# Adaptive-norm transformer block: two attention branches and gated feed-forward

A Trainium2 kernel in raw Bass, and a series of changes to it. Each change is traced through the code, then its result is given.

DVE multiplies streamed `w_ada` tiles by `c_act` and accumulates them in the two halves of `acc`; for all but the last two of the twelve pieces, PE sums each half over partitions into `tb`, and ACT copies the result into `mods` or `gate1`. For the large products SP streams weight slots into a ring of four, ACT makes the high part with `high`, DVE the low part with `low`, and PE runs three matmuls per product. Attention heads pass through the three banks of `zb` while projection slots accumulate in `gemm` (those of `kvA` in `zb`), in the order that `ORDER`, `END` and `START` lay down at build time. All ordering between engines is by hand-counted semaphores: `tb_full` and `tb_empty` count fills and releases of `tb`, `ada_used` counts modulation tiles, and `hi_made`, `lo_made` and `slot_used` count weight slots.

## The inputs

The reference program's inputs, by name, type and shape:

~~~text
x: float32 [1, 256, 2048]
c: float32 [1, 2048]
w_ada: float32 [1, 2048, 12288]
b_ada: float32 [1, 12288]
g_mix: float32 [1, 2048]
w_in: float32 [1, 2048, 4352]
b_in: float32 [1, 4352]
rel_bias: float32 [32, 16]
sinks: float32 [1, 16]
g_out_a: float32 [1, 1024]
g_out_b: float32 [1, 1024]
w_o: float32 [1, 2048, 2048]
b_o: float32 [1, 2048]
g_ffn: float32 [1, 2048]
w_gate: float32 [1, 2048, 5632]
w_up: float32 [1, 2048, 5632]
w_down: float32 [1, 5632, 2048]
g_final: float32 [2048]
~~~

## The kernel

This version passes the check below. Parts that the changes do not touch are left out, as marked.

~~~python
from contextlib import ExitStack
import math
import numpy as np
import concourse.bass as bass
from concourse import mybir
F32 = mybir.dt.float32
F32R = mybir.dt.float32r
BF16 = mybir.dt.bfloat16
ALU = mybir.AluOpType
ACT = mybir.ActivationFunctionType
P = 128
D = 2048
TOK = 256
NBLK = TOK // P
KC = D // P
FF = 5632
FC = FF // P
HEADS = 16
DH = 64
EPS = 1e-6
VECS = 89
SCALE = DH ** -0.5
NEG = -1e30
BUCKETS, MAX_DISTANCE, CHUNK = 32, 128, 64
REL = 2 * P + P - 1
QA, KA, VA, QS, KS, VS = 0, 1024, 1152, 1280, 2304, 3328
N = 512
HALF = 1024
GROUPS_IN = [("kvA", KA, "kv", 4), ("qA0", QA, "T", 8), ("qA1", QA + N, "T", 8),
             ("kS0", KS, "T", 8), ("qS0", QS, "T", 8), ("vS0", VS, "N", 8),
             ("kS1", KS + N, "T", 8), ("qS1", QS + N, "T", 8), ("vS1", VS + N, "N", 8)]
IN_SLOTS = sum(g[3] for g in GROUPS_IN)
OUT_SLOTS = 2 * 4 * 4
MAIN = IN_SLOTS + OUT_SLOTS
EARLY = 10
SUM2_AFTER = 5
ORDER = ([(0, 0), (0, 1)] + [(g, s) for g in (1, 2) for s in range(4)]
         + [(1, 4), (0, 2), (2, 4), (0, 3), (1, 5), (1, 6), (1, 7), (2, 5), (2, 6), (2, 7)]
         + [(g, s) for g in range(3, len(GROUPS_IN)) for s in range(GROUPS_IN[g][3])]
         + [(len(GROUPS_IN) + n, s) for n in range(OUT_SLOTS // 4) for s in range(4)])
END = [max(t for t in range(MAIN) if ORDER[t][0] == g) + 1 for g in range(len(GROUPS_IN) + OUT_SLOTS // 4)]
RING = 4
AHEAD = 3
F_ITERS = FF // N
F_SLOTS = 16
DOWN_BASE = MAIN + F_ITERS * F_SLOTS
DOWN_SLOTS = FC // 2
ADA_RING1 = 8
ADA_RING = 2
PIECE = (0, 2, 1, 3) + tuple(range(4, 12))
ADA_ITERS = 8
Z = 3
START = [17 + 2 * n for n in range(24)] + [65, 67, 69, 71, 72, 74, 76, 77]
STEP2, STEP3 = 3, 5
def heads_at(slot, lag):
    return [n for n in range(2 * HEADS) if START[n] + lag == slot]
def group_at(slot):
    g, s = ORDER[slot]
    return g, s, GROUPS_IN[g][3] if g < len(GROUPS_IN) else 4
def ended_in(slot, kinds):
    return [g for g, group in enumerate(GROUPS_IN) if END[g] == slot + 1 and group[2] in kinds]
def ada_tiles(slot):
    double = (10, 12, 14, 16, 20, 24, 27, 30, 36, 40, 44, 50)
    n = slot - EARLY + sum(d < slot for d in double)
    return [k for k in range(n, n + 1 + (slot in double)) if k < 6 * KC]
T_JOBS = ([(22, "gate1", 0), (23, "gate1", 1), (37, "gate1", 2), (38, "gate1", 3), (53, "col", 6)]
          + [(56 + j, "oA", j) for j in range(4)]
          + [(70, "oB", 0), (72, "col", 7), (74, "oB", 1), (77, "oB", 2), (83, "oB", 3), (85, "col", 8), (96, "col", 9)])
T0 = 6
def t_jobs_after(slot):
    return [(i, kind, j) for i, (at, kind, j) in enumerate(T_JOBS) if at == slot]
def fills_until(kind, index):
    return T0 + next(i for i, job in enumerate(T_JOBS) if job[1:] == (kind, index)) + 1
OA_DONE_SLOT = 53
OB_DONE_SLOT = 83
MEAN_LAG, INV_LAG, REFINE_LAG = 2, 3, 4
BO_LOAD_SLOT = 62
BO_AT = {64: 0, 66: 1, 68: 2, 70: 3}
SCALE2_SLOT = 98
X2_AT = {91: [0, 1], 95: [2, 3], 99: [4, 5]}
def build(nc, x, c, w_ada, b_ada, g_mix, w_in, b_in, rel_bias, sinks, g_out_a, g_out_b, w_o, b_o,
# ... lines 82 to 86 left out
    def over_partitions(row_ap):
        return row_ap.partition_broadcast(P)
    with ExitStack() as ctx:
        def sb(name, shape, dt=F32, stack=ctx):
            return stack.enter_context(nc.sbuf_tensor(name, shape, dt))
        def sem(name):
            return ctx.enter_context(nc.semaphore(name))
# ... lines 94 to 165 left out
            causal = gated[:, 2 * P:3 * P]
            vecs = gated[:, 3 * P:4 * P]
            junk = bias[:, 12:16, :].rearrange("p h j -> p (h j)")
        hid_hi = sb("hid_hi", [P, FC, TOK], F32R)
        hid_lo = sb("hid_lo", [P, FC, TOK], F32R)
        table_d = nc.dram_tensor("table_d", [HEADS, REL + 1], F32, kind="Internal")
        gemm = ctx.enter_context(nc.psum_tensor("gemm", [P, 4, N], F32))
        zb = ctx.enter_context(nc.psum_tensor("zb", [P, Z, N], F32))
        tb = ctx.enter_context(nc.psum_tensor("tb", [P, N], F32))
        c_in = sem("c_in")
        vecs_in = sem("vecs_in")
        const_in = sem("const_in")
        x_in = sem("x_in")
        vb_in = sem("vb_in")
        raw_in = [sem(f"raw_in{i}") for i in range(RING)]
        ada1_in = [sem(f"ada1_in{i}") for i in range(ADA_RING1)]
        ada_in = [sem(f"ada_in{i}") for i in range(ADA_RING)]
        hi_made = sem("hi_made")
        lo_made = sem("lo_made")
# ... lines 185 to 226 left out
        chained = sem("chained")
        gate_free = sem("gate_free")
        up_free = sem("up_free")
        hid_high = sem("hid_high")
        stage_free = sem("stage_free")
        gate2_made = sem("gate2_made")
        gate2_kept = sem("gate2_kept")
        down_free = sem("down_free")
        norm_made = sem("norm_made")
        x2_scaled = sem("x2_scaled")
        fin1_made = sem("fin1_made")
        gfin_in = sem("gfin_in")
        fin_made = sem("fin_made")
        stored = sem("stored")
        N_IN = len(GROUPS_IN)
        V_IN = [g for g, s in enumerate(GROUPS_IN) if s[2] == "N"]
        A_IN = [g for g, s in enumerate(GROUPS_IN) if s[2] == "T"]
        PAIRS_X, PAIRS_O = KC // 2, 4
        PART_A, PART_B, PART_2 = PAIRS_X, PAIRS_X + PAIRS_O, PAIRS_X + 2 * PAIRS_O
        ACT_MAIN = len(A_IN) + 1
        DVE_MAIN = len(V_IN) + 1 + 8
        def wait_banks(eng, g):
            if g == 0:
                eng.wait_ge(zb_empty, PAIRS_X + HEADS // 2)
            if g < 3:
                return
            o = g - 2
            if o < N_IN and GROUPS_IN[o][2] != "N":
                eng.wait_ge(act_evicted, sum(1 for k in range(o + 1) if GROUPS_IN[k][2] != "N"))
            if o >= N_IN or GROUPS_IN[o][2] != "T":
                eng.wait_ge(dve_evicted, sum(1 for k in range(o + 1) if k >= N_IN or GROUPS_IN[k][2] != "T"))
        def banks(g):
            return 2 * (g % 2)
        block = ctx.enter_context(nc.Block())
        @block.sync
        def _(sp):
            def load_first(k):
                q, kc = divmod(k, KC)
                sp.dma_start(ada1[:, k % ADA_RING1, :], w_ada[:, kc, PIECE[q] * HALF:(PIECE[q] + 1) * HALF]
                             ).then_inc(ada1_in[k % ADA_RING1], 16)
            sp.dma_start(ident[:], ident_c).then_inc(c_in, 16)
            rows = lambda v: v.rearrange("l (r p) -> (l r) p", p=P)
            sp.dma_start(vecs[0:KC, :], rows(c)).then_inc(c_in, 16)
            for k in range(3):
                load_first(k)
            row = KC
            for src in (rows(g_mix), rows(g_ffn), rows(g_out_a), rows(g_out_b),
                        rows(b_in[:, QS:QS + 1024]), rows(b_in[:, KS:KS + 1024]), rows(b_in[:, QA:QA + 1024]),
                        rows(b_in[:, KA:KA + P])):
                sp.dma_start(vecs[row:row + src.shape[0], :], src).then_inc(vecs_in, 16)
                row += src.shape[0]
            for k in range(3, ADA_RING1):
                load_first(k)
            for dst, src in ((tri[:], tri_c), (causal, causal_c), (flip[:], flip_c), (band[:], band_c),
                             (onehot[:], onehot_c), (rel_sb[:], rel_bias)):
                sp.dma_start(dst, src).then_inc(const_in, 16)
            for b in range(NBLK):
                sp.dma_start(resid[:, b, :], x_d[:, b, :]).then_inc(x_in, 16)
            def load_raw(t):
                g, s, _ = group_at(t)
                if t >= RING:
# ... lines 288 to 296 left out
                else:
                    half, n = divmod(g - N_IN, 4)
                    src = w_o[:, 8 * half + 2 * s:8 * half + 2 * s + 2, n * N:(n + 1) * N]
                    dst = raw[:, r, :].rearrange("p (k n) -> p k n", k=2)
                sp.dma_start(dst, src).then_inc(raw_in[r], 16)
            def load_ada(k):
                q, kc = 4 + k // KC, k % KC
                if k >= ADA_RING:
                    sp.wait_ge(ada_used, 64 + k - ADA_RING + 1)
                sp.dma_start(ada[:, k % ADA_RING, :], w_ada[:, kc, q * HALF:(q + 1) * HALF]
                             ).then_inc(ada_in[k % ADA_RING], 16)
            between = {24: range(RING), 41: [4], 42: [5], 43: [6], 46: [7], 49: [8], 51: [9], 53: [10], 55: [11], 57: [12]}
            for k in range(ADA_RING1, 4 * KC):
                sp.wait_ge(ada_used, k - ADA_RING1 + 1)
                load_first(k)
                for t in between.get(k, []):
                    load_raw(t)
            sp.dma_start(bvS[:], over_partitions(b_in[0, VS:VS + 1024])).then_inc(vb_in, 16)
            sp.dma_start(bvA[:], over_partitions(b_in[0, VA:VA + P])).then_inc(vb_in, 16)
            sp.dma_start(sink[:], over_partitions(sinks[0, :])).then_inc(vb_in, 16)
            for t in range(EARLY + AHEAD, EARLY + RING + AHEAD):
# ... lines 318 to 320 left out
            for t in range(EARLY, MAIN):
# ... lines 322 to 326 left out
                if t == BO_LOAD_SLOT:
                    sp.wait_ge(tb_full, fills_until("oA", 3))
                    sp.wait_ge(ssq_made, 4)
                    sp.dma_start(bo[:], over_partitions(b_o[0, :])).then_inc(bo_in, 16)
            def gate_up(first, end, half):
                with sp.Fori(0, end - first) as i:
                    for k in range(F_SLOTS):
# ... lines 334 to 338 left out
                        if half is not None and k % 4 == 0:
                            j = k // 4
                            sp.wait_ge(ada_used, i * 4 + (160 + KC * half + j - ADA_RING + 1))
                            sp.dma_start(ada[:, j % ADA_RING, :],
                                         w_ada[:, bass.ds(i * 4 + j, 1), (10 + half) * HALF:(11 + half) * HALF]
# ... lines 344 to 358 left out
            sp.wait_ge(fin_made, 3)
            sp.dma_start(out_d[:, 0, 3 * N:4 * N], fin[:, 0, 3 * N:4 * N]).then_inc(stored, 16)
            sp.wait_ge(stored, 16 * 3)
        @block.gpsimd
        def _(pool):
            nc.gpsimd.memset(ones[:], 1.0).then_inc(fills_made, 1)
            nc.gpsimd.memset(negones[:], -1.0).then_inc(fills_made, 1)
            for q in range(12):
                if 2 <= q < 6:
                    pool.wait_ge(tb_full, q + 1)
                elif q >= 6:
                    pool.wait_ge(tb_full, fills_until(*{4: ("gate1", 1), 5: ("gate1", 3)}.get(q - 2, ("col", q - 2))))
                nc.gpsimd.memset(acc[:, q % 2, :], 0.0).then_inc(acc_clear, 1)
                pool.wait_ge(acc_clear, q + 1)
                pool.dma_start(acc[0:1, q % 2, :], b_ada[:, PIECE[q] * HALF:(PIECE[q] + 1) * HALF]).then_inc(acc_seed, 16)
                pool.wait_ge(acc_seed, 16 * (q + 1))
            pool.wait_ge(slot_used, DOWN_BASE)
            pool.dma_start(gfin[:], over_partitions(g_final)).then_inc(gfin_in, 16)
        @block.tensor
        def _(pe):
            mm, tr = nc.tensor.matmul, nc.tensor.transpose
            pe.wait_ge(c_in, 16 * 2)
            tr(tb[:, 0:KC], vecs[0:KC, :], ident[0:KC, 0:KC]).then_inc(tb_full, 1)
            pe.wait_ge(vecs_in, 16 * 8)
            pe.wait_ge(tb_empty, 1)
            tr(tb[:, 0:VECS], vecs[0:VECS, :], ident[0:VECS, 0:VECS]).then_inc(tb_full, 1)
            pe.wait_ge(const_in, 16 * 6)
            mm(zb[0:HEADS, 0, 0:REL + 1], rel_sb[:], onehot[:], start=True, stop=True).then_inc(zb_full, 1)
            for j in range(PAIRS_X):
                if j == 0:
                    pe.wait_ge(diag_made, 2)
                    pe.wait_ge(x_in, 32)
                if j >= 2:
                    pe.wait_ge(zb_empty, j - 1)
# ... lines 393 to 400 left out
            for j in range(HEADS // 2):
                pe.wait_ge(zb_empty, PAIRS_X + j - 1)
                bank = (1 + PAIRS_X + j) % Z
                mm(zb[:, bank, :], flip[:], table_rows[:, 2 * j:2 * j + 2, :], start=True, stop=False)
                mm(zb[:, bank, :], ident_bf[:], band_bf[:].unsqueeze(1).broadcast_to([P, 2, 2 * P]),
                   start=False, stop=True).then_inc(zb_full, 1)
            def sum_cols(q):
                for n in range(8):
                    last = mm(tb[:, n:n + 1], acc[:, q % 2, n * P:(n + 1) * P], ones[:, 0:1],
                              start=True, stop=True, skip_group_check=True)
                return last
            pe.wait_ge(fills_made, 2)
            def first_sum(q):
                pe.wait_ge(ada_used, (q + 1) * KC)
                pe.wait_ge(tb_empty, q + 2)
                sum_cols(q).then_inc(tb_full, 1)
            for q in range(2):
                first_sum(q)
            def tokens_out(g, r, kcs, first, last_kc, hi, lo, width=N, base=0, wbase=0, wstep=N):
                for j, kc in enumerate(kcs):
                    for b in range(NBLK):
                        o = gemm[:, banks(g) + b, 0:width] if width == N else zb[:, 2, b * width:(b + 1) * width]
                        a_hi, a_lo = hi[:, kc, b * P:(b + 1) * P], lo[:, kc, b * P:(b + 1) * P]
                        h = w_hi[:, r, wbase + j * wstep:wbase + j * wstep + width]
                        l = w_lo[:, r, wbase + j * wstep:wbase + j * wstep + width]
                        st = first and j == 0 and (width == N or b == 0)
                        mm(o, a_hi, h, start=st, stop=False, skip_group_check=True)
                        mm(o, a_lo, h, start=False, stop=False, skip_group_check=True)
                        end = mm(o, a_hi, l, start=False, stop=(last_kc and j == len(kcs) - 1), skip_group_check=True)
                return end
            def columns_out(g, r, kcs, first, last_kc, hi, lo, ntiles=4, wstep=N):
                for j, kc in enumerate(kcs):
                    for n in range(ntiles):
                        o = (zb[:, 1, 0:TOK] if ntiles == 1 else
                             gemm[:, banks(g) + n // 2, (n % 2) * TOK:(n % 2 + 1) * TOK])
                        h = w_hi[:, r, j * wstep + n * P:j * wstep + (n + 1) * P]
                        l = w_lo[:, r, j * wstep + n * P:j * wstep + (n + 1) * P]
                        st = first and j == 0 and n % 2 == 0
                        mm(o, h, hi[:, kc, :], start=st, stop=False, skip_group_check=True)
                        mm(o, h, lo[:, kc, :], start=False, stop=False, skip_group_check=True)
                        end = mm(o, l, hi[:, kc, :], start=False, stop=(last_kc and j == len(kcs) - 1), skip_group_check=True)
                return end
# ... lines 443 to 526 left out
            def t_job(i, kind, j):
                pe.wait_ge(tb_empty, T0 + i)
                if kind == "gate1":
                    q = 4 + j // 2
                    pe.wait_ge(ada_used, (q + 1) * KC)
                    last = mm(tb[:], ones[:], acc[:, q % 2, (j % 2) * N:(j % 2 + 1) * N], start=True, stop=True)
                elif kind == "col":
                    pe.wait_ge(ada_used, (j + 1) * KC)
                    last = sum_cols(j)
                else:
# ... lines 537 to 541 left out
                    for cc in range(2):
                        for b in range(NBLK):
                            last = tr(tb[:, cc * TOK + b * P:cc * TOK + (b + 1) * P],
                                      o[:, b, (2 * j + cc) * P:(2 * j + cc + 1) * P], ident[:])
                last.then_inc(tb_full, 1)
            def x2_transposed(j):
                pe.wait_ge(dve_evicted, DVE_MAIN - 3 + j // 2)
                if j < Z:
                    pe.wait_ge(kept, 2 * HEADS)
                else:
                    pe.wait_ge(zb_empty, PAIRS_X + 8 + j - Z + 1)
                for cc in range(2):
                    for b in range(NBLK):
                        last = tr(zb[:, j % Z, cc * TOK + b * P:cc * TOK + (b + 1) * P],
                                  resid[:, b, (2 * j + cc) * P:(2 * j + cc + 1) * P], ident[:])
                last.then_inc(zb_full, 1)
# ... lines 558 to 576 left out
            pe.wait_ge(diag_made, 4)
            pe.wait_ge(zb_empty, PAIRS_X + 8 + PAIRS_X)
            mm(zb[:, 0, 0:TOK], ones[:], gated[:, 0:TOK], start=True, stop=True).then_inc(zb_full, 1)
            with pe.Fori(0, F_ITERS) as i:
                for k in range(F_SLOTS):
# ... lines 582 to 589 left out
                    columns_out(k // 8, k % RING, range(2 * s, 2 * s + 2), s == 0, s == 7, act_hi, act_lo
                                ).then_inc(slot_used, 1)
            pe.wait_ge(ada_used, 12 * KC)
            pe.wait_ge(tb_empty, T0 + len(T_JOBS))
            for j in range(4):
                mm(zb[:, j, :] if j < Z else tb[:], ones[:], acc[:, j // 2, (j % 2) * N:(j % 2 + 1) * N],
# ... lines 596 to 599 left out
                    g, ss = divmod(s, DOWN_SLOTS)
                    if ss == 0:
                        pe.wait_ge(down_free, i * 4 + (2 * g + 2))
                    pe.wait_ge(lo_made, i * (2 * DOWN_SLOTS) + (DOWN_BASE + s + 1))
                    tokens_out(g, s % RING, range(2 * ss, 2 * ss + 2), ss == 0, ss == DOWN_SLOTS - 1, hid_hi, hid_lo
                               ).then_inc(slot_used, 1)
        @block.scalar
        def _(act):
            A = nc.scalar.activation
            nc.scalar.preload_act_table(ACT.Silu)
            act.sem_inc(gate_free, 1)
            act.wait_ge(tb_full, 1)
            A(c_act[:], tb[:, 0:KC], ACT.Silu).then_inc(c_made, 1)
            nc.scalar.preload_act_table_set("natural_log_exp_and_others")
            act.wait_ge(c_made, 1)
            act.sem_inc(tb_empty, 1)
            act.wait_ge(tb_full, 2)
            A(cols[:, KC:VECS], tb[:, KC:VECS], ACT.Copy).then_inc(cols_made, 1)
            act.wait_ge(cols_made, 1)
            act.sem_inc(tb_empty, 1)
            A(qbias[:, 0:8], cols[:, 64:72], ACT.Copy, scale=SCALE).then_inc(c_made, 1)
            A(qbias[:, 8:16], cols[:, 80:88], ACT.Copy, scale=SCALE).then_inc(c_made, 1)
            act.wait_ge(zb_full, 1)
            A(yT[0:HEADS, 0:2, :].rearrange("p a b -> p (a b)")[:, 0:REL + 1], zb[0:HEADS, 0, 0:REL + 1],
              ACT.Copy).then_inc(table_kept, 1)
            act.wait_ge(table_kept, 1)
            act.dma_start(table_d.ap(), yT[0:HEADS, 0:2, :].rearrange("p a b -> p (a b)")[:, 0:REL + 1]).then_inc(table_out, 16)
            act.wait_ge(table_out, 16)
            act.dma_start(table_rows[:], bass.AP(table_d, 0, [[1, P], [REL + 1, HEADS], [1, 2 * P]])).then_inc(rows_in, 16)
            def first_inv_rms(n):
                v, y = stat[:, 6 * n:6 * n + 2], stat[:, 6 * n + 2:6 * n + 4]
                act.wait_ge(mean_made, n + 1)
                A(y, v, ACT.Ln).then_inc(lns_made, 1)
                act.wait_ge(lns_made, n + 1)
                A(y, y, ACT.Exp, scale=-0.5).then_inc(inv_made, 1)
# ... lines 635 to 639 left out
            for j in range(PAIRS_X):
                act.wait_ge(zb_full, 2 + j)
                A(yT[:, 2 * j:2 * j + 2, :], zb[:, (1 + j) % Z, :].rearrange("p (a b) -> p a b", a=2),
                  ACT.Copy).then_inc(zb_empty, 1)
            for j in range(HEADS // 2):
                act.wait_ge(zb_full, 2 + PAIRS_X + j)
                A(bias[:, 2 * j:2 * j + 2, :], zb[:, (1 + PAIRS_X + j) % Z, :].rearrange("p (a b) -> p a b", a=2),
                  ACT.Copy).then_inc(zb_empty, 1)
            def first_take(q):
                act.wait_ge(tb_full, 3 + q)
                piece, half = divmod(PIECE[q], 2)
                A(mods[:, piece, half * 8:(half + 1) * 8], tb[:, 0:8], ACT.Copy).then_inc(tb_empty, 1)
            first_take(0)
            def split_pair(j, pair, src, scale, shift, hi, release=None):
                if j >= 2:
                    act.wait_ge(part_lo, j - 1)
                for cc in range(2):
                    k = 2 * pair + cc
                    A(stage[:, j % 2, cc * TOK:(cc + 1) * TOK], src(cc), ACT.Identity, scale=scale[:, k:k + 1],
                      bias=0.0 if shift is None else shift[:, k:k + 1]).then_inc(part_full, 1)
                act.wait_ge(part_full, 2 * j + 2)
                if release is not None:
                    act.sem_inc(release, 1)
                A(hi[:, 2 * pair:2 * pair + 2, :], stage[:, j % 2, :].rearrange("p (a b) -> p a b", a=2),
                  ACT.Copy).then_inc(part_hi, 1)
            def high(r, loaded, used):
                act.wait_ge(raw_in[r], loaded)
                if used is not None:
                    act.wait_ge(slot_used, used)
                A(w_hi[:, r, :], raw[:, r, :], ACT.Copy).then_inc(hi_made, 1)
            def high_main(t):
                high(t % RING, 16 * (t // RING + 1), t - RING + 1 if t >= RING else None)
            for t in range(RING):
                high_main(t)
            first_take(1)
            act.wait_ge(scale_made, 1)
            for j in range(PAIRS_X // 2):
                split_pair(j, j, lambda cc: yT[:, 2 * j + cc, :], scale1, mods[:, 0, :], act_hi)
            for t in range(RING, EARLY + AHEAD):
                high_main(t)
                if t == SUM2_AFTER + RING:
                    first_take(2)
            first_take(3)
            act.wait_ge(scale_made, 2)
            for j in range(PAIRS_X // 2, PAIRS_X):
                split_pair(j, j, lambda cc: yT[:, 2 * j + cc, :], scale1, mods[:, 0, :], act_hi)
            def evict(g):
# ... lines 687 to 689 left out
                if kind == "kv":
                    A(kA[0:DH, 0, :], zb[0:DH, 1, 0:TOK], ACT.Identity, bias=cols[0:DH, 88:89])
                    A(kA[DH:P, 1, :], zb[DH:P, 1, 0:TOK], ACT.Identity, bias=cols[DH:P, 88:89]).then_inc(act_evicted, 1)
                    act.wait_ge(act_evicted, 1)
                    act.dma_start(kA[DH:P, 0, :], kA[0:DH, 0, :]).then_inc(kA_in, 16)
# ... lines 695 to 707 left out
            def softmax_exp(n):
                act.wait_ge(shifted, n + 1)
                pr = prob[:, n % Z, :]
                A(pr[:, 0:P], pr[:, 0:P], ACT.Exp, bias=negmax[:, n, 0:1], accum_out=den[:, n, 0:1])
                A(pr[:, P:3 * P], pr[:, P:3 * P], ACT.Exp, bias=negmax[:, n, 1:2],
                  accum_out=den[:, n, 1:2]).then_inc(exped, 1)
            def softplus(n):
                pr = prob[:, n % Z, :]
                act.wait_ge(scored, n + 1)
                A(pr, zb[:, n % Z, 0:3 * P], ACT.Abs).then_inc(absed, 1)
                act.wait_ge(absed, n - HEADS + 1)
                A(pr, pr, ACT.Exp, scale=-1.0).then_inc(exped, 1)
                act.wait_ge(exped, n + 1)
                A(pr, pr, ACT.Ln, bias=1.0).then_inc(logged, 1)
            def keep(n):
                act.wait_ge(valued, n + 1)
                o, h = (oA, n) if n < HEADS else (oB, n - HEADS)
                A(o[:, :, h, :], zb[:, n % Z, 3 * P:4 * P].rearrange("p (b d) -> p b d", b=NBLK), ACT.Copy).then_inc(kept, 1)
            def weights_out(n):
                act.wait_ge(second, n + 1)
                A(probT[:, n % Z, :], zb[:, n % Z, 0:3 * P], ACT.Copy if n < HEADS else ACT.Exp).then_inc(probs, 1)
            def t_take(i, kind, j):
                act.wait_ge(tb_full, T0 + i + 1)
                if kind == "gate1":
                    A(gate1[:, j * N:(j + 1) * N], tb[:], ACT.Copy).then_inc(tb_empty, 1)
                elif kind == "col":
                    A(mods[:, j // 2, (j % 2) * 8:(j % 2 + 1) * 8], tb[:, 0:8], ACT.Copy).then_inc(tb_empty, 1)
                else:
                    base, g0, hi = (PART_A, 48, oTa_hi) if kind == "oA" else (PART_B, 56, oTb_hi)
                    if kind == "oB" and j == 0:
                        act.wait_ge(slot_used, IN_SLOTS)
                    split_pair(base + j, j, lambda cc: tb[:, cc * TOK:(cc + 1) * TOK], cols[:, g0:g0 + 8], None, hi, tb_empty)
            sums = 2
            def squares(row, b, src, col=0, out=junk):
                nonlocal sums
                act.wait_ge(ssq_made, sums)
                sums += 1
                A(out[:, 0:src.shape[1]], src, ACT.Square,
                  accum_out=ssq[:, row, b, col:col + 1]).then_inc(ssq_made, 1)
            def x2_take(j):
                act.wait_ge(zb_full, 2 + PAIRS_X + HEADS // 2 + j)
                A(yT[:, 2 * j:2 * j + 2, :], zb[:, j % Z, :].rearrange("p (a b) -> p a b", a=2), ACT.Copy).then_inc(zb_empty, 1)
            def x2_squares(n):
                act.wait_ge(dve_evicted, DVE_MAIN - 3 + n)
                for b in range(NBLK):
                    squares(3, b, resid[:, b, n * N:(n + 1) * N], n, probT[:].rearrange("p z j -> p (z j)"))
# ... lines 754 to 793 left out
            with act.Fori(0, F_ITERS) as i:
                for k in range(F_SLOTS):
                    t = MAIN + k + AHEAD
                    high(t % RING, i * (4 * F_SLOTS) + 16 * (t // RING + 1), i * F_SLOTS + (t - RING + 1))
                    if k == 7:
                        act.wait_ge(slot_used, i * F_SLOTS + (MAIN + 8))
                        act.wait_ge(stage_free, i + 1)
                        A(stage[:], gemm[:, 0:2, :], ACT.Silu).then_inc(gate_free, 1)
                act.wait_ge(up_free, i + 2)
                A(hid_hi[:, bass.ds(i * 4, 4), :], stage[:].rearrange("p a (b t) -> p (a b) t", b=2),
                  ACT.Copy).then_inc(hid_high, 1)
            for j in range(4):
                act.wait_ge(gate2_made, 4)
# ... lines 807 to 822 left out
            act.wait_ge(norm_made, 1)
            A(fin[:, 1, 0:3 * N], fin[:, 1, 0:3 * N], ACT.Copy, scale=stat[:, 25:26]).then_inc(fin1_made, 1)
        @block.vector
        def _(dve):
            V = nc.vector
            links = 0
            norms = 0
            def link(ins):
                nonlocal links
                links += 1
                ins.then_inc(chained, 1)
                dve.wait_ge(chained, links)
            def mean_square(s, sums, width):
                V.tensor_scalar(stat[:, s:s + 2], sums, 1.0 / width, EPS, ALU.mult, ALU.add).then_inc(mean_made, 1)
            def refine(s):
                nonlocal norms
                norms += 1
                v, y, t = (stat[:, s + 2 * j:s + 2 * j + 2] for j in range(3))
                dve.wait_ge(inv_made, norms)
                link(V.scalar_tensor_tensor(t, y, -0.5, y, ALU.mult, ALU.mult))
                link(V.tensor_tensor(t, t, v, ALU.mult))
                link(V.scalar_tensor_tensor(v, t, 1.5, y, ALU.add, ALU.mult))
            def inv_rms(s, sums, width):
                mean_square(s, sums, width)
                refine(s)
            dve.sem_inc(up_free, 1)
            dve.sem_inc(stage_free, 1)
            dve.sem_inc(down_free, 4)
            dve.wait_ge(c_made, 1)
            def add_tile(q, kc, w, first_wait, before):
                if kc == 0:
                    dve.wait_ge(acc_seed, first_wait)
                else:
                    dve.wait_ge(ada_used, before)
                V.scalar_tensor_tensor(acc[:, q % 2, :], w, c_act[:, kc:kc + 1], acc[:, q % 2, :],
                                       ALU.mult, ALU.add).then_inc(ada_used, 1)
            for k in range(KC):
                dve.wait_ge(ada1_in[k % ADA_RING1], 16 * (k // ADA_RING1 + 1))
                add_tile(0, k, ada1[:, k % ADA_RING1, :], 16, k)
            dve.wait_ge(const_in, 16 * 6)
            V.tensor_copy(ident_bf[:], ident[:]).then_inc(cast_made, 1)
            V.tensor_copy(causal_bf[:], causal).then_inc(cast_made, 1)
            V.tensor_copy(band_bf[:], band[:]).then_inc(cast_made, 1)
            dve.wait_ge(ssq_made, 2)
            inv_rms(0, ssq[:, 0, :, 0], D)
            for b in range(NBLK):
                V.tensor_scalar(diag[:, b, :], ident[:], stat[:, b:b + 1], None, ALU.mult).then_inc(diag_made, 1)
            def low(r, made, used):
                dve.wait_ge(hi_made, made)
                if used is not None:
                    dve.wait_ge(slot_used, used)
                V.tensor_tensor(w_lo[:, r, :], raw[:, r, :], w_hi[:, r, :].bitcast(F32), ALU.subtract).then_inc(lo_made, 1)
            def low_pair(j, pair, hi, lo):
                dve.wait_ge(part_hi, j + 1)
                V.tensor_tensor(lo[:, 2 * pair:2 * pair + 2, :], stage[:, j % 2, :].rearrange("p (a b) -> p a b", a=2),
                                hi[:, 2 * pair:2 * pair + 2, :].bitcast(F32), ALU.subtract).then_inc(part_lo, 1)
            def low_main(t):
                low(t % RING, t + 1, t - RING + 1 if t >= RING else None)
            def scale_first(h):
                dve.wait_ge(tb_empty, 4 + 2 * h)
                V.scalar_tensor_tensor(scale1[:, 8 * h:8 * h + 8], mods[:, 1, 8 * h:8 * h + 8], 1.0,
                                       cols[:, 16 + 8 * h:24 + 8 * h], ALU.add, ALU.mult).then_inc(scale_made, 1)
            low_at = {26: 0, 28: 1, 30: 2, 37: 3, 41: 4, 43: 5, 45: 6, 47: 7, 49: 8, 51: 9, 54: 10, 56: 11, 58: 12}
            for k in range(KC, 4 * KC):
                dve.wait_ge(ada1_in[k % ADA_RING1], 16 * (k // ADA_RING1 + 1))
                q = k // KC
                add_tile(q, k % KC, ada1[:, k % ADA_RING1, :], 16 * (q + 1), k)
                if k == 2 * KC:
                    scale_first(0)
                j = k - 2 * KC - 1
                if 0 <= j < PAIRS_X // 2:
                    low_pair(j, j, act_hi, act_lo)
                if k in low_at:
                    low_main(low_at[k])
            scale_first(1)
            for j in range(PAIRS_X // 2, PAIRS_X):
                low_pair(j, j, act_hi, act_lo)
            dve.wait_ge(vb_in, 48)
            def evict(g):
                dve.wait_ge(slot_used, END[g])
                for b in range(NBLK):
                    if g == 0:
                        last = V.tensor_tensor(vA[:, b, :], zb[:, 2, b * P:(b + 1) * P], bvA[:], ALU.add)
                    else:
                        dst, col = (vS0, 0) if g == 5 else (vS1, N)
                        last = V.tensor_tensor(dst[:, b, :], gemm[:, banks(g) + b, :], bvS[:, col:col + N], ALU.add)
                last.then_inc(dve_evicted, 1)
            def add_output(g):
                n = (g - N_IN) % 4
                dve.wait_ge(slot_used, END[g])
                s = 6 if g < N_IN + 4 else 12
                for b in range(NBLK):
                    link(V.scalar_tensor_tensor(gated[:], gemm[:, banks(g) + b, :], stat[:, s + b:s + b + 1],
                                                gate1[:, n * N:(n + 1) * N], ALU.mult, ALU.mult))
                    rs = resid[:, b, n * N:(n + 1) * N]
                    link(V.tensor_tensor(rs, rs, gated[:], ALU.add))
                dve.sem_inc(dve_evicted, 1)
            def shift(n):
                dve.wait_ge(scored, n + 1)
                z, pr = zb[:, n % Z, :], prob[:, n % Z, :]
                V.tensor_tensor_reduce(pr[:, 0:P], z[:, 0:P], bias[:, n, P:2 * P], 1.0, sink[:, n:n + 1],
                                       ALU.add, ALU.max, rowmax[:, n, 0:1])
                V.tensor_tensor_reduce(pr[:, P:3 * P], z[:, P:3 * P], bias[:, n, :], 1.0, sink[:, n:n + 1],
                                       ALU.add, ALU.max, rowmax[:, n, 1:2]).then_inc(maxed, 1)
                dve.wait_ge(maxed, n + 1)
                V.tensor_scalar(negmax[:, n, :], rowmax[:, n, :], -1.0, None, ALU.mult).then_inc(shifted, 1)
            def softplus_end(n):
                dve.wait_ge(logged, n - HEADS + 1)
                pr = prob[:, n % Z, :]
                V.scalar_tensor_tensor(pr, zb[:, n % Z, 0:3 * P], 0.0, pr, ALU.max, ALU.add).then_inc(broken, 1)
            for u in range(EARLY, MAIN):
                low_main(u + AHEAD)
# ... lines 935 to 942 left out
                if u == OA_DONE_SLOT:
                    dve.wait_ge(exped, HEADS)
                    dve.wait_ge(kept, HEADS)
                    V.tensor_tensor(sink_part[:], negmax[:], sink[:].unsqueeze(2).broadcast_to([P, HEADS, NBLK]),
                                    ALU.add).then_inc(sink_ready, 1)
                    dve.wait_ge(sink_exped, 1)
                    link(V.tensor_tensor(den[:], den[:], sink_part[:], ALU.add))
# ... lines 950 to 954 left out
                if u in BO_AT:
                    if BO_AT[u] == 0:
                        dve.wait_ge(bo_in, 16)
                        dve.wait_ge(tb_empty, fills_until("gate1", 3))
                    part = slice(BO_AT[u] * N, (BO_AT[u] + 1) * N)
                    link(V.tensor_tensor(bo[:, part], bo[:, part], gate1[:, part], ALU.mult))
# ... lines 961 to 963 left out
                for done, row, s in ((OA_DONE_SLOT, 1, 6), (OB_DONE_SLOT, 2, 12)):
                    if u == done + MEAN_LAG:
                        dve.wait_ge(ssq_made, 2 * row + 2)
                        mean_square(s, ssq[:, row, :, 0], HALF)
                    if u == done + REFINE_LAG:
# ... lines 969 to 976 left out
                if u == SCALE2_SLOT:
                    dve.wait_ge(tb_empty, T0 + len(T_JOBS))
                    V.scalar_tensor_tensor(scale2[:], mods[:, 4, :], 1.0, cols[:, 32:48], ALU.add, ALU.mult).then_inc(scale_made, 1)
                if u >= IN_SLOTS and (u - IN_SLOTS) % 4 == 3:
                    add_output(group_at(u)[0])
# ... lines 982 to 984 left out
            for b in range(NBLK):
                V.tensor_scalar(diag[:, b, :], ident[:], stat[:, 18 + b:19 + b], None, ALU.mult).then_inc(diag_made, 1)
            dve.wait_ge(scale_made, 3)
            dve.wait_ge(zb_full, 2 + PAIRS_X + HEADS // 2 + PAIRS_X)
            def scaled(j):
                dve.wait_ge(zb_empty, PAIRS_X + 8 + j + 1)
                for k in (2 * j, 2 * j + 1):
                    V.scalar_tensor_tensor(yT[:, k, :], yT[:, k, :], scale2[:, k:k + 1], zb[:, 0, 0:TOK],
                                           ALU.mult, ALU.mult).then_inc(x2_scaled, 1)
            def low_x2(j):
                dve.wait_ge(part_hi, PART_2 + j + 1)
                dve.wait_ge(x2_scaled, 2 * j + 2)
                for k in (2 * j, 2 * j + 1):
                    last = V.scalar_tensor_tensor(act_lo[:, k, :], yT[:, k, :], mods[:, 3, k:k + 1],
                                                  act_hi[:, k, :].bitcast(F32), ALU.add, ALU.subtract)
                last.then_inc(part_lo, 1)
# ... lines 1001 to 1005 left out
            def gate_up(first, end, half):
                with dve.Fori(0, end - first) as i:
                    for k in range(F_SLOTS):
                        t = MAIN + first * F_SLOTS + k + AHEAD
                        low(t % RING, i * F_SLOTS + (t + 1), i * F_SLOTS + (t - RING + 1))
                        if half is not None and k % 4 == 0:
                            j = k // 4
                            n = 6 * KC + KC * half + j
                            dve.wait_ge(ada_in[j % ADA_RING], i * 32 + 16 * (n // ADA_RING + 1))
                            dve.wait_ge(acc_seed, 16 * (11 + half))
                            dve.wait_ge(ada_used, i * 4 + (4 * KC + n))
                            V.scalar_tensor_tensor(acc[:, half, :], ada[:, j % ADA_RING, :], c_act[:, bass.ds(i * 4 + j, 1)],
# ... lines 1018 to 1048 left out
            def last_group(b):
                V.scalar_tensor_tensor(fin[:, b, 3 * N:4 * N], resid[:, b, 3 * N:4 * N], stat[:, 24 + b:25 + b],
                                       gfin[:, 3 * N:4 * N], ALU.mult, ALU.mult).then_inc(fin_made, 1)
# ... lines 1052 to 1073 left out
_INS = ["x", "c", "w_ada", "b_ada", "g_mix", "w_in", "b_in", "rel_bias", "sinks", "g_out_a", "g_out_b", "w_o",
        "b_o", "g_ffn", "w_gate", "w_up", "w_down", "g_final"]
def kernel(**inputs):
# ... lines 1077 to 1082 left out
    for name, a in given.items():
        arrays[f"in_{name}"] = a
        args[name] = nc.dram_tensor(f"in_{name}", a.shape, mybir.dt.from_np(a.dtype), kind="ExternalInput").ap()
    out = nc.dram_tensor("out_dram", (1, TOK, D), F32, kind="ExternalOutput").ap()
# ... lines 1087 to 1090 left out
~~~

## The check

Each version is built for the chip and then run in the instruction-level simulator with its race detector on. The run must end, and the outputs must be finite and agree with the reference within bounds. A version can fail by a data race (a PSUM bank conflict among them), a semaphore race, a deadlock, NaN or inf, wrong values, a read of memory that it has not written, or a refusal by the build. The simulator fills memory that was never written with NaN and refuses most reads of bytes that still belong to an earlier tile.

## Change 1, to the kernel above

~~~diff
--- before.py
+++ after.py
@@ -649,7 +649,8 @@
                 act.wait_ge(tb_full, 3 + q)
                 piece, half = divmod(PIECE[q], 2)
                 A(mods[:, piece, half * 8:(half + 1) * 8], tb[:, 0:8], ACT.Copy).then_inc(tb_empty, 1)
-            first_take(0)
+            for q in range(2):
+                first_take(q)
             def split_pair(j, pair, src, scale, shift, hi, release=None):
                 if j >= 2:
                     act.wait_ge(part_lo, j - 1)
@@ -671,7 +672,6 @@
                 high(t % RING, 16 * (t // RING + 1), t - RING + 1 if t >= RING else None)
             for t in range(RING):
                 high_main(t)
-            first_take(1)
             act.wait_ge(scale_made, 1)
             for j in range(PAIRS_X // 2):
                 split_pair(j, j, lambda cc: yT[:, 2 * j + cc, :], scale1, mods[:, 0, :], act_hi)
@@ -882,16 +882,24 @@
                 dve.wait_ge(tb_empty, 4 + 2 * h)
                 V.scalar_tensor_tensor(scale1[:, 8 * h:8 * h + 8], mods[:, 1, 8 * h:8 * h + 8], 1.0,
                                        cols[:, 16 + 8 * h:24 + 8 * h], ALU.add, ALU.mult).then_inc(scale_made, 1)
-            low_at = {26: 0, 28: 1, 30: 2, 37: 3, 41: 4, 43: 5, 45: 6, 47: 7, 49: 8, 51: 9, 54: 10, 56: 11, 58: 12}
-            for k in range(KC, 4 * KC):
-                dve.wait_ge(ada1_in[k % ADA_RING1], 16 * (k // ADA_RING1 + 1))
-                q = k // KC
-                add_tile(q, k % KC, ada1[:, k % ADA_RING1, :], 16 * (q + 1), k)
-                if k == 2 * KC:
+            dve.wait_ge(acc_seed, 16 * 2)
+            with dve.Fori(0, KC // ADA_RING1) as i:
+                for k in range(ADA_RING1):
+                    dve.wait_ge(ada1_in[k], i * 16 + 16 * (KC // ADA_RING1 + 1))
+                    dve.wait_ge(ada_used, i * ADA_RING1 + (KC + k))
+                    V.scalar_tensor_tensor(acc[:, 1, :], ada1[:, k, :], c_act[:, bass.ds(i * ADA_RING1 + k, 1)],
+                                           acc[:, 1, :], ALU.mult, ALU.add).then_inc(ada_used, 1)
+            for t in range(AHEAD):
+                low_main(t)
+            low_at = {5: 3, 9: 4, 11: 5, 13: 6, 15: 7, 17: 8, 19: 9, 22: 10, 24: 11, 26: 12}
+            for k in range(2 * KC):
+                dve.wait_ge(ada1_in[k % ADA_RING1], 16 * ((2 * KC + k) // ADA_RING1 + 1))
+                q = 2 + k // KC
+                add_tile(q, k % KC, ada1[:, k % ADA_RING1, :], 16 * (q + 1), 2 * KC + k)
+                if k == 0:
                     scale_first(0)
-                j = k - 2 * KC - 1
-                if 0 <= j < PAIRS_X // 2:
-                    low_pair(j, j, act_hi, act_lo)
+                if 1 <= k < 1 + PAIRS_X // 2:
+                    low_pair(k - 1, k - 1, act_hi, act_lo)
                 if k in low_at:
                     low_main(low_at[k])
             scale_first(1)
~~~

The change moves `first_take(1)` ahead of the four early `high_main` calls, rolls DVE's second run of `KC` modulation tiles into a `Fori` loop, and moves the low parts out of that run. Two things are to be checked: whether the loop's waits on `ada1_in` and `ada_used` name the right counts in every pass, and whether ACT's earlier wait on `tb_full` is met without `hi_made`.

`dve.Fori(0, KC // ADA_RING1)` makes two passes over eight ring slots. SP's `load_first` fills each slot with its third load for tiles 16 to 23 and its fourth for tiles 24 to 31, so the counts needed are 48 and 64. `i * 16 + 16 * (KC // ADA_RING1 + 1)` gives 48 and 64. `i * ADA_RING1 + (KC + k)` runs from 16 to 31, the number of tiles already added, so every update of `acc[:, 1, :]` follows the one before it. Both counts are right in both passes.

`first_take(1)` waits for `tb_full` at 4: two transposes, `first_sum(0)` and `first_sum(1)`. The last needs `tb_empty` at 3, given by two `act.sem_inc(tb_empty, 1)` and `first_take(0)`, and `ada_used` at 32. The loop reaches 32 waiting only on `ada1_in` and `ada_used`; SP's load of tile 31 needs `ada_used` at 24. `low_main(0)`, which needs `hi_made`, now stands after the loop. ACT then runs `high_main` for slots 0 to 3 before `act.wait_ge(scale_made, 1)`, so DVE's three `low_main` calls are served before `scale_first(0)`.

Verdict: it passes the check.

Result: the version passed the check.

## Change 2, on top of change 1

~~~diff
--- before.py
+++ after.py
@@ -649,8 +649,7 @@
                 act.wait_ge(tb_full, 3 + q)
                 piece, half = divmod(PIECE[q], 2)
                 A(mods[:, piece, half * 8:(half + 1) * 8], tb[:, 0:8], ACT.Copy).then_inc(tb_empty, 1)
-            for q in range(2):
-                first_take(q)
+            first_take(0)
             def split_pair(j, pair, src, scale, shift, hi, release=None):
                 if j >= 2:
                     act.wait_ge(part_lo, j - 1)
~~~

The change replaces ACT's loop over `first_take(0)` and `first_take(1)` by the single call `first_take(0)`. Two things are to be checked: whether `tb_empty` still reaches the count that `scale_first(0)` and the later `first_sum` calls wait for, and whether `mods[:, 1, 0:8]` is written from `tb` before `scale1` is computed from it.

ACT raises `tb_empty` by one for each fill of `tb` that it takes: twice by `act.sem_inc(tb_empty, 1)` after the two transposes, and once in `first_take(0)`. That makes 3. `first_sum(1)` waits for `q + 2`, which is 3, so PE still runs it. `scale_first(0)` waits for `4 + 2 * h`, which is 4, and that release belonged to `first_take(1)`.

DVE finishes the `Fori` loop and three `low_main` calls, adds tile 32 to bring `ada_used` to 33, and stops in `scale_first(0)`. ACT finishes `high_main` for slots 0 to 3 and stops at `act.wait_ge(scale_made, 1)`; its next release, `first_take(2)`, lies behind that wait. `scale_made` is raised only once `scale_first(0)` passes, so DVE waits for ACT and ACT for DVE. SP stops too, needing `ada_used` at 34 for tile 41.

For the second place, `first_take(1)` wrote `mods[:, 1, 0:8]`, since `PIECE[1]` is 2. `scale1` would be computed from values never taken from `tb`, but DVE stops at the wait, which stands before that read.

Verdict: it deadlocks.

Result: the version deadlocked.

~~~text
DeadlockException: Deadlock detected!
simulate(): machine quiescent with 19 timeline(s) still parked — deadlock:
  core 0 I-1388: parked on SemWait { wait: SyncWait { sync_type: semaphore, id: 127, ant_name: Some("tb_full"), wait_mode: sem_ge_imm, wait_value: Some(5), wait_reg: None }, receive_overhead_ns: 35 }
  core 0 I-1390: parked on DeviceAcquire { device: Engine { engine: Pool, component: WAIT_STAGE }, role: OTHER, parts: DeviceParts { mask: 65535, mode: 0 } }
  core 0 I-149: parked on SemWait { wait: SyncWait { sync_type: semaphore, id: 126, ant_name: Some("ada_used"), wait_mode: sem_ge_imm, wait_value: Some(34), wait_reg: None }, receive_overhead_ns: 0 }
[cut]
~~~

## Change 3, on top of change 1

~~~diff
--- before.py
+++ after.py
@@ -377,9 +377,9 @@
         @block.tensor
         def _(pe):
             mm, tr = nc.tensor.matmul, nc.tensor.transpose
-            pe.wait_ge(c_in, 16 * 2)
+            pe.wait_ge(vecs_in, 16 * 2)
             tr(tb[:, 0:KC], vecs[0:KC, :], ident[0:KC, 0:KC]).then_inc(tb_full, 1)
-            pe.wait_ge(vecs_in, 16 * 8)
+            pe.wait_ge(vecs_in, 16 * 10)
             pe.wait_ge(tb_empty, 1)
             tr(tb[:, 0:VECS], vecs[0:VECS, :], ident[0:VECS, 0:VECS]).then_inc(tb_full, 1)
             pe.wait_ge(const_in, 16 * 6)
~~~

The change makes PE's first transpose wait for `vecs_in` at `16 * 2` instead of `c_in`, and raises the wait before the second transpose to `16 * 10`. Two things are to be checked: whether `vecs_in` at `16 * 2` means that `ident` and `vecs[0:KC, :]` have landed, and whether the DMAs that increment `vecs_in` bring it to `16 * 10`.

SP's DMAs into `ident` and `vecs[0:KC, :]` still end in `.then_inc(c_in, 16)`. `vecs_in` is raised by the eight DMAs of the `for src in` loop, which fill rows 16 to 88. SP issues all eight with no wait between them, so they are in flight together on one semaphore. The Trainium skill's page on DMA says that a transfer's 16 increments come from engines that finish independently and that completion is not FIFO per issuing engine. A count of 32 can therefore come from the first two of the eight, from the last two, or from a mixture. The wait names no particular pair of transfers, which is a semaphore race at PE's first wait.

The harm is real on a chip: whichever pair arrives, neither is the load of `ident` or of `vecs[0:KC, :]`, and the transpose may read both before they land.

At the second place, eight DMAs of 16 give 128, and `16 * 10` is 160. That wait could not be met, but it stands after the first transpose, so the ambiguous wait for 32 is reached before it.

Verdict: it fails with a semaphore race.

Result: the version failed with a semaphore race.

~~~text
SemaphoreRace: PE (I-1432) waits for semaphore $101 vecs_in >= 32, which can be met by SP (I-57) (incremented it to 16), SP (I-58) (incremented it to 32) and also by SP (I-63) (incremented it to 112), SP (I-64) (incremented it to 128): on hardware the wait may pass after either.
~~~

## Change 4, on top of change 1

~~~diff
--- before.py
+++ after.py
@@ -34,8 +34,8 @@
 MAIN = IN_SLOTS + OUT_SLOTS
 EARLY = 10
 SUM2_AFTER = 5
-ORDER = ([(0, 0), (0, 1)] + [(g, s) for g in (1, 2) for s in range(4)]
-         + [(1, 4), (0, 2), (2, 4), (0, 3), (1, 5), (1, 6), (1, 7), (2, 5), (2, 6), (2, 7)]
+ORDER = ([(0, 0), (0, 1)] + [(g, s) for g in (1, 2) for s in range(4)] + [(0, 2), (0, 3)]
+         + [(g, s) for g in (1, 2) for s in range(4, 8)]
          + [(g, s) for g in range(3, len(GROUPS_IN)) for s in range(GROUPS_IN[g][3])]
          + [(len(GROUPS_IN) + n, s) for n in range(OUT_SLOTS // 4) for s in range(4)])
 END = [max(t for t in range(MAIN) if ORDER[t][0] == g) + 1 for g in range(len(GROUPS_IN) + OUT_SLOTS // 4)]
@@ -66,7 +66,7 @@
 T_JOBS = ([(22, "gate1", 0), (23, "gate1", 1), (37, "gate1", 2), (38, "gate1", 3), (53, "col", 6)]
           + [(56 + j, "oA", j) for j in range(4)]
           + [(70, "oB", 0), (72, "col", 7), (74, "oB", 1), (77, "oB", 2), (83, "oB", 3), (85, "col", 8), (96, "col", 9)])
-T0 = 6
+T0 = 5
 def t_jobs_after(slot):
     return [(i, kind, j) for i, (at, kind, j) in enumerate(T_JOBS) if at == slot]
 def fills_until(kind, index):
@@ -172,7 +172,6 @@
         gemm = ctx.enter_context(nc.psum_tensor("gemm", [P, 4, N], F32))
         zb = ctx.enter_context(nc.psum_tensor("zb", [P, Z, N], F32))
         tb = ctx.enter_context(nc.psum_tensor("tb", [P, N], F32))
-        c_in = sem("c_in")
         vecs_in = sem("vecs_in")
         const_in = sem("const_in")
         x_in = sem("x_in")
@@ -264,18 +263,7 @@
                 q, kc = divmod(k, KC)
                 sp.dma_start(ada1[:, k % ADA_RING1, :], w_ada[:, kc, PIECE[q] * HALF:(PIECE[q] + 1) * HALF]
                              ).then_inc(ada1_in[k % ADA_RING1], 16)
-            sp.dma_start(ident[:], ident_c).then_inc(c_in, 16)
-            rows = lambda v: v.rearrange("l (r p) -> (l r) p", p=P)
-            sp.dma_start(vecs[0:KC, :], rows(c)).then_inc(c_in, 16)
-            for k in range(3):
-                load_first(k)
-            row = KC
-            for src in (rows(g_mix), rows(g_ffn), rows(g_out_a), rows(g_out_b),
-                        rows(b_in[:, QS:QS + 1024]), rows(b_in[:, KS:KS + 1024]), rows(b_in[:, QA:QA + 1024]),
-                        rows(b_in[:, KA:KA + P])):
-                sp.dma_start(vecs[row:row + src.shape[0], :], src).then_inc(vecs_in, 16)
-                row += src.shape[0]
-            for k in range(3, ADA_RING1):
+            for k in range(ADA_RING1):
                 load_first(k)
             for dst, src in ((tri[:], tri_c), (causal, causal_c), (flip[:], flip_c), (band[:], band_c),
                              (onehot[:], onehot_c), (rel_sb[:], rel_bias)):
@@ -365,7 +353,7 @@
             nc.gpsimd.memset(negones[:], -1.0).then_inc(fills_made, 1)
             for q in range(12):
                 if 2 <= q < 6:
-                    pool.wait_ge(tb_full, q + 1)
+                    pool.wait_ge(tb_full, q)
                 elif q >= 6:
                     pool.wait_ge(tb_full, fills_until(*{4: ("gate1", 1), 5: ("gate1", 3)}.get(q - 2, ("col", q - 2))))
                 nc.gpsimd.memset(acc[:, q % 2, :], 0.0).then_inc(acc_clear, 1)
@@ -377,10 +365,7 @@
         @block.tensor
         def _(pe):
             mm, tr = nc.tensor.matmul, nc.tensor.transpose
-            pe.wait_ge(c_in, 16 * 2)
-            tr(tb[:, 0:KC], vecs[0:KC, :], ident[0:KC, 0:KC]).then_inc(tb_full, 1)
-            pe.wait_ge(vecs_in, 16 * 8)
-            pe.wait_ge(tb_empty, 1)
+            pe.wait_ge(vecs_in, 16 * 10)
             tr(tb[:, 0:VECS], vecs[0:VECS, :], ident[0:VECS, 0:VECS]).then_inc(tb_full, 1)
             pe.wait_ge(const_in, 16 * 6)
             mm(zb[0:HEADS, 0, 0:REL + 1], rel_sb[:], onehot[:], start=True, stop=True).then_inc(zb_full, 1)
@@ -412,7 +397,7 @@
             pe.wait_ge(fills_made, 2)
             def first_sum(q):
                 pe.wait_ge(ada_used, (q + 1) * KC)
-                pe.wait_ge(tb_empty, q + 2)
+                pe.wait_ge(tb_empty, q + 1)
                 sum_cols(q).then_inc(tb_full, 1)
             for q in range(2):
                 first_sum(q)
@@ -606,17 +591,21 @@
         @block.scalar
         def _(act):
             A = nc.scalar.activation
-            nc.scalar.preload_act_table(ACT.Silu)
+            act.dma_start(ident[:], ident_c).then_inc(vecs_in, 16)
+            rows = lambda v: v.rearrange("l (r p) -> (l r) p", p=P)
+            row = 0
+            for src in (rows(c), rows(g_mix), rows(g_ffn), rows(g_out_a), rows(g_out_b),
+                        rows(b_in[:, QS:QS + 1024]), rows(b_in[:, KS:KS + 1024]), rows(b_in[:, QA:QA + 1024]),
+                        rows(b_in[:, KA:KA + P])):
+                act.dma_start(vecs[row:row + src.shape[0], :], src).then_inc(vecs_in, 16)
+                row += src.shape[0]
             act.sem_inc(gate_free, 1)
             act.wait_ge(tb_full, 1)
-            A(c_act[:], tb[:, 0:KC], ACT.Silu).then_inc(c_made, 1)
-            nc.scalar.preload_act_table_set("natural_log_exp_and_others")
-            act.wait_ge(c_made, 1)
-            act.sem_inc(tb_empty, 1)
-            act.wait_ge(tb_full, 2)
-            A(cols[:, KC:VECS], tb[:, KC:VECS], ACT.Copy).then_inc(cols_made, 1)
+            A(cols[:, 0:VECS], tb[:, 0:VECS], ACT.Copy).then_inc(cols_made, 1)
             act.wait_ge(cols_made, 1)
             act.sem_inc(tb_empty, 1)
+            A(c_act[:], cols[:, 0:16], ACT.Silu).then_inc(c_made, 1)
+            nc.scalar.preload_act_table_set("natural_log_exp_and_others")
             A(qbias[:, 0:8], cols[:, 64:72], ACT.Copy, scale=SCALE).then_inc(c_made, 1)
             A(qbias[:, 8:16], cols[:, 80:88], ACT.Copy, scale=SCALE).then_inc(c_made, 1)
             act.wait_ge(zb_full, 1)
@@ -646,7 +635,7 @@
                 A(bias[:, 2 * j:2 * j + 2, :], zb[:, (1 + PAIRS_X + j) % Z, :].rearrange("p (a b) -> p a b", a=2),
                   ACT.Copy).then_inc(zb_empty, 1)
             def first_take(q):
-                act.wait_ge(tb_full, 3 + q)
+                act.wait_ge(tb_full, 2 + q)
                 piece, half = divmod(PIECE[q], 2)
                 A(mods[:, piece, half * 8:(half + 1) * 8], tb[:, 0:8], ACT.Copy).then_inc(tb_empty, 1)
             for q in range(2):
@@ -879,7 +868,7 @@
             def low_main(t):
                 low(t % RING, t + 1, t - RING + 1 if t >= RING else None)
             def scale_first(h):
-                dve.wait_ge(tb_empty, 4 + 2 * h)
+                dve.wait_ge(tb_empty, 3 + 2 * h)
                 V.scalar_tensor_tensor(scale1[:, 8 * h:8 * h + 8], mods[:, 1, 8 * h:8 * h + 8], 1.0,
                                        cols[:, 16 + 8 * h:24 + 8 * h], ALU.add, ALU.mult).then_inc(scale_made, 1)
             dve.wait_ge(acc_seed, 16 * 2)
~~~

The change loads `ident` and `vecs` from ACT's queue, merges the two opening transposes into one, takes `c_act` from `cols`, and puts the last two `kvA` slots side by side in `ORDER`. Two things are to be checked: whether every `tb_full` and `tb_empty` count, `T0` included, fits one fill fewer, and whether the new `END` values suit the evictions and the heads in `START`.

`vecs_in` gets `ident` and nine row loads, ten DMAs; `16 * 10` is their total, and the rows add up to 89, `VECS`. One transpose then makes `tb_full` 1. `first_sum(q)` waits for `tb_empty` at `q + 1`: 1 from ACT's `sem_inc` after `cols_made`, 2 from `first_take(0)`. `first_take(q)` waits for `2 + q`, and Pool clears for piece `q` at `tb_full` equal to `q`, the sum of piece `q - 2`. `scale_first` waits for 3 and 5: one release plus two takes, then plus four. One transpose and four sums make 5, which is `T0`, so `t_job`, `t_take` and `fills_until` count on correctly. `c_act` reads `cols` after the `cols_made` wait.

`kvA` now ends with slot 11, `qA0` with 15, `qA1` with 19, so `END` is 12, 16, 20; later groups keep their slots. ACT's `kv` eviction is still its first, fitting `act.wait_ge(act_evicted, 1)`. Head 0 starts at slot 17, after both; head 8, the first of `qA1`'s 512 columns, starts at 33. `kvA` uses `zb` banks 1 and 2, which heads 1 and 2 take from slots 19 and 21.

Verdict: it passes the check.

Result: the version passed the check.

## Change 5, on top of change 1

~~~diff
--- before.py
+++ after.py
@@ -264,9 +264,9 @@
                 q, kc = divmod(k, KC)
                 sp.dma_start(ada1[:, k % ADA_RING1, :], w_ada[:, kc, PIECE[q] * HALF:(PIECE[q] + 1) * HALF]
                              ).then_inc(ada1_in[k % ADA_RING1], 16)
-            sp.dma_start(ident[:], ident_c).then_inc(c_in, 16)
+            sp.dma_start(ident[:], ident_c).then_inc(vecs_in, 16)
             rows = lambda v: v.rearrange("l (r p) -> (l r) p", p=P)
-            sp.dma_start(vecs[0:KC, :], rows(c)).then_inc(c_in, 16)
+            sp.dma_start(vecs[0:KC, :], rows(c)).then_inc(vecs_in, 16)
             for k in range(3):
                 load_first(k)
             row = KC
@@ -377,9 +377,9 @@
         @block.tensor
         def _(pe):
             mm, tr = nc.tensor.matmul, nc.tensor.transpose
-            pe.wait_ge(c_in, 16 * 2)
+            pe.wait_ge(vecs_in, 16 * 2)
             tr(tb[:, 0:KC], vecs[0:KC, :], ident[0:KC, 0:KC]).then_inc(tb_full, 1)
-            pe.wait_ge(vecs_in, 16 * 8)
+            pe.wait_ge(vecs_in, 16 * 10)
             pe.wait_ge(tb_empty, 1)
             tr(tb[:, 0:VECS], vecs[0:VECS, :], ident[0:VECS, 0:VECS]).then_inc(tb_full, 1)
             pe.wait_ge(const_in, 16 * 6)
~~~

The change drops `c_in` from use: the DMAs into `ident` and `vecs[0:KC, :]` increment `vecs_in`, and PE waits for it at `16 * 2` and then `16 * 10`. Two things are to be checked: whether `vecs_in` can reach `16 * 2` only after those two DMAs have landed, and whether `16 * 10` covers every DMA that the second transpose reads.

Ten SP DMAs now raise `vecs_in` by 16 each: `ident`, `vecs[0:KC, :]`, and the eight of the `for src in` loop. Between the second and the third SP issues only `load_first(k)` for three slots, which holds no wait, so all ten can be in flight together. The Trainium skill's page on DMA states that a transfer's increments come from up to 16 engines finishing independently, that completion is not FIFO per issuing engine, and that each in-flight slot should have a semaphore of its own.

`pe.wait_ge(vecs_in, 16 * 2)` can therefore be met by the first two DMAs, or by the loads of `rows(g_mix)` and `rows(g_ffn)`, or by part of several. The wait does not establish that `ident` and `vecs[0:KC, :]` have landed. This is a semaphore race at PE's first wait, and a chip could transpose rows not yet written.

The second wait asks for `16 * 10`, which is 160, the sum over all ten DMAs. It can pass only when every one is complete, so it covers all that the second transpose reads. The race at 32 stands before it.

Verdict: it fails with a semaphore race.

Result: the version failed with a semaphore race.

~~~text
SemaphoreRace: PE (I-1432) waits for semaphore $101 vecs_in >= 32, which can be met by SP (I-52) (incremented it to 16), SP (I-53) (incremented it to 32) and also by SP (I-57) (incremented it to 48), SP (I-58) (incremented it to 64): on hardware the wait may pass after either.
~~~
